# A change to a kernel

A Trainium2 kernel in raw Bass for eight cores. Each change is traced through the code before it is run; then its result is given, and at the end why.

## The inputs

From the reference program:

~~~python
D_MODEL = 1024
BATCH = 4
SEQ = 8192
DEPTH = 1
GLA_HEADS = 4
GLA_DV = D_MODEL // GLA_HEADS
GLA_DK = GLA_DV // 2
GLA_RANK = 16
GLA_TAU = 16.0
GLA_CHUNK = 64
SWA_HD = 64
SWA_HEADS = D_MODEL // SWA_HD
SWA_KV_HEADS = 2
SWA_WINDOW = 128
ROPE_DIM = SWA_HD // 4
ROPE_THETA = 500000.0
D_FF = 2816
CONV_W = 3
N_BRANCH = 2
LN_EPS = 1e-5
RMS_EPS = 1e-6
ALPHA = (2.0 * DEPTH) ** 0.25
BETA = (8.0 * DEPTH) ** -0.25
N_MOD = 6
SPLITS = (
    GLA_HEADS * GLA_DK,
    GLA_HEADS * GLA_DK,
    GLA_HEADS * GLA_DV,
    GLA_HEADS * GLA_DV,
    GLA_RANK,
    SWA_HEADS * SWA_HD,
    SWA_KV_HEADS * SWA_HD,
    SWA_KV_HEADS * SWA_HD,
    N_BRANCH * D_MODEL,
)
D_IN = sum(SPLITS)
SPLIT_POINTS = tuple(int(v) for v in np.cumsum(SPLITS)[:-1])
def setup_inputs(seed: int = 0) -> dict:
    key = jax.random.key(seed)
    ks = jax.random.split(key, 20)
    f32 = jnp.float32
    L, D = DEPTH, D_MODEL
    nrm = lambda k, shape, s: jax.random.normal(k, shape, f32) * s
    return {
        "x": nrm(ks[0], (BATCH, SEQ, D), 1.0),
        "c": nrm(ks[1], (BATCH, D), 1.0),
        "positions": jnp.broadcast_to(jnp.arange(SEQ, dtype=jnp.int32), (BATCH, SEQ)),
        "w_ada": nrm(ks[2], (L, D, N_MOD * D), 0.5 * D ** -0.5),
        "b_ada": nrm(ks[3], (L, N_MOD * D), 0.01),
        "w_in": nrm(ks[4], (L, D, D_IN), D ** -0.5),
        "gla_w_lr": nrm(ks[5], (L, GLA_RANK, GLA_HEADS * GLA_DK), GLA_RANK ** -0.5),
        "gla_b_lr": nrm(ks[6], (L, GLA_HEADS * GLA_DK), 0.01),
        "gla_norm_g": 1.0 + nrm(ks[7], (L, GLA_DV), 0.01),
        "swa_sinks": nrm(ks[8], (L, SWA_HEADS), 1.0),
        "w_o": nrm(ks[9], (L, D, D), BETA * D ** -0.5),
        "ln1_g": 1.0 + nrm(ks[10], (L, D), 0.01),
        "ln1_b": nrm(ks[11], (L, D), 0.01),
        "w_up": nrm(ks[12], (L, D, 2 * D_FF), D ** -0.5),
        "conv_w": nrm(ks[13], (L, CONV_W, 2 * D_FF), CONV_W ** -0.5),
        "conv_b": nrm(ks[14], (L, 2 * D_FF), 0.01),
        "w_down": nrm(ks[15], (L, D_FF, D), BETA * D_FF ** -0.5),
        "ln2_g": 1.0 + nrm(ks[16], (L, D), 0.01),
        "ln2_b": nrm(ks[17], (L, D), 0.01),
    }
~~~

## The kernel

This version passes the check below. Parts that the changes do not touch are left out, as marked.

~~~python
import numpy as np
from contextlib import ExitStack
import concourse.bass as bass
import concourse.mybir as mybir
from concourse.bass_utils import run_bass_kernel_spmd
F32 = mybir.dt.float32
BF16 = mybir.dt.bfloat16
I32 = mybir.dt.int32
AF = mybir.ActivationFunctionType
ALU = mybir.AluOpType
D = 1024
KC = 8
# ... lines 13 to 30 left out
class Sig:
# ... lines 32 to 35 left out
    def up(self, *event):
        self.n += 1
        self.value[event] = self.n
        return 1
    def landed(self, *event):
        self.n += 16
        self.value[event] = self.n
        return 16
    def of(self, *event):
        return self.value[event] if self.counted else 1
# ... lines 46 to 51 left out
class Region:
    def __init__(self, nc, start, end):
        self.nc, self.at, self.end = nc, start, end
    def put(self, name, shape, dt=F32):
        size = int(np.prod(shape[1:])) * (2 if dt == BF16 else 4)
        start = self.at
        self.at = (start + size + 31) // 32 * 32
        assert self.at <= self.end, (name, self.at, self.end)
        return self.nc.alloc_sbuf_tensor_at(name, list(shape), dt, offset=start)
def pre_steps(first, step):
    out = list(first)
    for g in range(NG + 1):
# ... lines 64 to 70 left out
        out += [("row", 0, i) for i in ROWS.get(g, ())]
    return out
PE_FIRST = [("mod", 0, 0)] + [("xT", 0, i) for i in range(4)]
PE_PRE = [("lra", "g", 0), ("k", "g", 0), ("z", "g", 0), ("z", "g", 1), ("kT", "b", 0), ("kT", "b", 1), ("k", "g", 1), ("z", "g", 2), ("z", "g", 3),
          ("G", "b", 0), ("G", "b", 1), ("k", "g", 2), ("G", "b", 2), ("G", "b", 3), ("k", "g", 3), ("G", "b", 4), ("G", "b", 5),
          ("xT", "n", 0), ("xT", "n", 1), ("xT", "n", 2), ("xT", "n", 3), ("xT0", "b", 0), ("G", "b", 6), ("G", "b", 7)]
ACT_FIRST = [("ln", 0, 0), ("ln", 0, 1), ("ln", 0, 2), ("ln", 0, 3), ("trig", 0, 0), ("xT", 0, 0), ("xT", 0, 2)]
ACT_PRE = [("lra", "g", 0), ("z", "g", 0), ("z", "g", 1), ("kT", "b", 0), ("kT", "b", 1), ("ln0", "b", 0), ("w", "g", 0), ("z", "g", 2), ("w", "g", 1), ("ln", "n", 0),
           ("z", "g", 3), ("w", "g", 2), ("ln", "n", 1), ("ln", "n", 2), ("w", "g", 3), ("ln", "n", 3), ("xT", "n", 0), ("xT", "n", 2)]
DVE_FIRST = [("ln", 0, 0), ("ln", 0, 1), ("ln", 0, 2), ("ln", 0, 3), ("consts", 0, 0), ("mod", 0, 0), ("xT", 0, 1), ("xT", 0, 3)]
DVE_PRE = [("ln0", "b", 0), ("ln", "n", 0), ("ln", "n", 1), ("z", "g", 0), ("z", "g", 1), ("w", "g", 0), ("G", "b", 0), ("z", "g", 2), ("G", "b", 1), ("w", "g", 1),
           ("ln", "n", 2), ("G", "b", 2), ("z", "g", 3), ("G", "b", 3), ("w", "g", 2), ("ln", "n", 3), ("G", "b", 4), ("w", "g", 3), ("G", "b", 5),
           ("xT", "n", 1), ("xT", "n", 3), ("G", "b", 6), ("G", "b", 7)]
POOL_FIRST = [("ln", 0, 0), ("ln", 0, 1), ("ln", 0, 2), ("ln", 0, 3)]
POOL_PRE = [("ln0", "b", 0), ("ln", "n", 0), ("ln", "n", 1), ("ln", "n", 2), ("ln", "n", 3), ("casts", "g", 0)]
def mix_steps(step):
    out = []
    for s in range(NSUB + 2):
# ... lines 89 to 105 stand in the diff
            ("D", 0, 0): [("S", 0, 3)]}
DVE_JOIN = {("xT", 0, 0): [("Gb", 0, 0), ("Gb", 0, 1)], ("kv", 0, 0): [("Gb", 0, 2)], ("z", 0, 0): [("GT", 0, 1), ("Gb", 0, 3)],
            ("qb", 0, 0): [("GT", 0, 3)]}
POOL_JOIN = {("kv", 0, 0): [("wo", 0, 0), ("wo", 0, 1)], ("qb", 0, 1): [("wo", 0, 2)], ("ln", 1, 0): [("wo", 0, 3)],
             ("D", 0, 0): [("wo", 0, kc) for kc in range(4, 8)]}
def joined(order, places):
    out = []
    for unit in order:
        out.append(unit)
        out += places.get(unit, ())
    return out
def ffn_order():
    out = [("ln", -1, 0), ("xT", -1, 0)]
    for s in range(4):
        out += [("ln", 0, s)] + ([("halo", 0, 0)] if s == 3 else []) + [("xT", 0, s)]
    for i in range(NTILE):
        out += [("edge", i, 0)]
        more = i + 1 < NTILE
        for p in range(22):
            out += [("up", i, p)]
# ... lines 126 to 128 left out
        if more:
            out += [("xT", i + 1, 0), ("xT", i + 1, 1)]
        for g in range(8):
            out += [("down", i, g)]
            if more and g in (0, 2):
                out += [("ln", i + 1, 2 + g // 2)]
            if more and g in (3, 5):
                out += [("xT", i + 1, 2 + g // 4)]
# ... lines 137 to 139 left out
def build():
# ... lines 141 to 171 left out
    with st:
# ... lines 173 to 175 left out
        wreg = Region(nc, SBUF_BASE, SBUF_END)
        w512 = {}
        for key in (("v", 0), ("v", 1), ("qb", 0), ("qb", 1), ("q", 0), ("k", 0), ("r", 0), ("r", 1), ("ga", 0), ("ga", 1), ("gb", 0), ("gb", 1)):
            w512[key] = wreg.put("w_%s%d" % key, [128, KC, 512], BF16)
        w_sm = wreg.put("w_sm", [128, KC, 272], BF16)
        w_o_at = wreg.at
        w_o = wreg.put("w_o_sb", [128, KC, D], BF16)
        p2_at = wreg.at
        ident_at = SBUF_END - 256
        ident_bf = Region(nc, ident_at, SBUF_END).put("ident_bf", [128, 128], BF16)
        c_start = ident_at - 11040
        creg = Region(nc, c_start, ident_at)
# ... lines 188 to 203 left out
        kT = creg.put("kT", [128, 2, 128], BF16)
# ... lines 205 to 218 left out
        c_end = creg.at
        tri, pmask, selc, freq8 = cst[:, 0:128], cst[:, 128:256], cst[:, 256:258], cst[:, 258:266]
        ADA = [(v, hh) for v in range(6) for hh in range(2)]
        slab_key = [("gb", 1), ("gb", 0), ("ga", 1), ("ga", 0), ("r", 1), ("r", 0), ("qb", 1), ("qb", 0), ("q", 0), ("v", 1), ("v", 0), ("gb", 1)]
        eps_ln, eps_rms, one_col, mhalf = small[:, 0:1], small[:, 1:2], small[:, 2:3], small[:, 3:4]
        r2 = Region(nc, p2_at, c_start)
        zt = r2.put("zt", [128, 512])
        E1 = r2.put("E1", [128, 512])
# ... lines 227 to 232 stand in the diff
        early_end = r2.at
        xr = [r2.put("xr%d" % i, [128, D]) for i in range(4)]
        own_at = r2.at
        ln_bc = r2.put("ln_bc", [128, 2, D])
        P = r2.put("P", [128, 16, 128], BF16)
        T = r2.put("T", [128, 4, 256], BF16)
        AT = r2.put("AT", [128, 4, 128], BF16)
        sq = r2.put("sq", [128, 256], BF16)
        r2.at += 512
# ... lines 242 to 248 stand in the diff
        SB = r2.put("SB", [128, D], BF16)
        qT = r2.put("qT", [128, 8, 128], BF16)
        U = r2.put("U", [128, 4, 256])
        gate1_at = r2.at
        PTc = r2.put("PTc", [128, 8, 128], BF16)
        PTp = r2.put("PTp", [128, 8, 128], BF16)
        ya = r2.put("ya", [128, D])
# ... lines 256 to 262 stand in the diff
        rowb = [r0.put("rowb%d" % i, [1, 512]) for i in range(2)]
        lraP = r0.put("lraP", [17, 512])
        kTM = r0.put("kTM", [128, 4, 512], BF16)
        r1 = Region(nc, p2_at, early_end)
        pt_ = [r1.put("pt%d" % i, [128, 512]) for i in range(2)]
        pL = [r1.put("pL%d" % i, [128, 512]) for i in range(4)]
        kout = r1.put("kout", [128, 4, 512], BF16)
        r1 = Region(nc, own_at, c_start)
        hp_at = r1.at
        hp = [r1.put("hp%d" % i, [128, 4, D], BF16) for i in range(3)]
        hTp_at = r1.at
        hTp = r1.put("hTp", [128, KC, 512], BF16)
        G = r1.put("G", [128, 4, D])
        r1 = Region(nc, hTp_at, c_start)
# ... lines 277 to 279 left out
        Gb = Region(nc, hp_at + free[1] * 8192, c_start).put("Gb", [128, 4, D], BF16)
        GT = Region(nc, hp_at + free[0] * 8192, c_start).put("GT", [128, 4, KC, 128], BF16)
        al = Region(nc, p2_at, early_end)
        cbt = al.put("cbt", [128, 384])
        al.at = p2_at + 2048
        posi = al.put("posi", [128, NSUB + 1], I32)
        al.at = p2_at + 4096
        angf, angt, angk, angkf = (al.put(n, [128, NSUB + 1, 8], dt) for n, dt in (("angf", F32), ("angt", F32), ("angk", I32), ("angkf", F32)))
        r1 = Region(nc, c_end, ident_at)
# ... lines 289 to 291 left out
        s0 = r1.put("s0", [128, 4])
# ... lines 293 to 295 left out
        r3 = Region(nc, SBUF_BASE, ident_at)
        w_up = [r3.put("w_up%d" % i, [128, KC, 512], BF16) for i in range(11)]
        w_down = r3.put("w_down_sb", [128, 22, D], BF16)
        assert r3.at <= early_end
# ... lines 300 to 317 left out
        w_col = {("k", 0): 272, ("q", 0): 784, ("v", 0): 1296, ("v", 1): 1808, ("qb", 0): 2320, ("qb", 1): 2832, ("r", 0): 3344, ("r", 1): 3856,
                 ("ga", 0): 4368, ("ga", 1): 4880, ("gb", 0): 5392, ("gb", 1): 5904}
        up_key = [("v", 0), ("v", 1), ("qb", 0), ("qb", 1), ("q", 0), ("k", 0), ("r", 0), ("r", 1), ("ga", 0), ("ga", 1), ("gb", 0)]
# ... lines 321 to 323 left out
        PE_MIX, ACT_MIX, DVE_MIX, POOL_MIX = (joined([("xT", 0, 0)] + mix_steps(step), places) for step, places in (
            (PE_STEP, PE_JOIN), (ACT_STEP, ACT_JOIN), (DVE_STEP, DVE_JOIN), (POOL_STEP, POOL_JOIN)))
        norms = [("p",) + (g * 4 + s,) for name, g, s in DVE_RUN if name == "ln"] + [("ln", 0)] + [(name, i) for name, i, a in DVE_MIX if name in ("ln", "ln1")]
# ... lines 327 to 332 left out
        for name, i, a in FFN:
            if name == "up":
                acc_uses += [("up", i, a, 0), ("up", i, a, 1)]
            elif name == "down":
                acc_uses += [("down", i, a)]
# ... lines 338 to 352 left out
        p_pre, p_mix, p_ffn = sig("p_pre"), sig("p_mix"), sig("p_ffn")
        a_silc, a_trig, a_xn, a_hTp, a_lraP, a_z, a_w, a_kTM, a_GT, a_U, a_hT, a_lra, a_v, a_kv, a_qtm, a_kqT, a_P, a_es, a_E, a_e, a_sq, \
            a_rms, a_qT, a_kT, a_sil, a_RA, a_SB, a_yT, a_h2T, a_halo, a_acc, a_gelu, a_norm = (
            sig("a_" + n) for n in ("silc", "trig", "xn", "hTp", "lraP", "z", "w", "kTM", "GT", "U", "hT", "lra", "v", "kv", "qtm", "kqT", "P",
                "es", "E", "e", "sq", "rms", "qT", "kT", "sil", "RA", "SB", "yT", "h2T", "halo", "acc", "gelu", "norm"))
        v_c, v_sc, v_ang, v_row, v_one, v_stat, v_hTp, v_ls, v_scan, v_tot, v_kout, v_s0, v_G, v_Gb, v_GT, v_hT, v_ropek, v_ropeq, v_cp, v_m, v_AT, v_U, \
            v_ein, v_qm, v_km, v_PT, v_den, v_tb, v_tb2, v_ya, v_RA, v_x, v_h2T, v_halo, v_edge, v_acc, v_dn = (
            sig("v_" + n) for n in ("c", "sc", "ang", "row", "one", "stat", "hTp", "ls", "scan", "tot", "kout", "s0", "G", "Gb", "GT", "hT", "ropek", "ropeq",
                "cp", "m", "AT", "U", "ein", "qm", "km", "PT", "den", "tb", "tb2", "ya", "RA", "x", "h2T", "halo", "edge", "acc", "dn"))
        g_init, g_rstd, g_wo, g_ktm, g_qtm, g_T, g_RA, g_y, g_aff, g_init3, g_edge, g_f, g_out = (
            sig("g_" + n) for n in ("init", "rstd", "wo", "ktm", "qtm", "T", "RA", "y", "aff", "init3", "edge", "f", "out"))
# ... lines 364 to 378 left out
        def sync_program(sy):
# ... lines 380 to 415 left out
            for g in range(NG):
# ... lines 417 to 419 left out
                for i in ROWS.get(g, ()):
# ... lines 421 to 423 left out
            sy.wait_ge(p_mix.sem, p_mix.of("kv", -1))
# ... lines 425 to 492 left out
                elif name == "out":
                    sy.wait_ge(g_out.sem, g_out.of(i, a))
                    k = 4 * i + a
                    sy.dma_start(out=out_d[k * 128:(k + 1) * 128, :], in_=xbs[k % 2][:, :]).then_inc(d_out[k % 2].sem, d_out[k % 2].landed(i, a))
                    if a < 2:
                        load_xb(i, a + 2)
# ... lines 499 to 510 stand in the diff
                freed[b] = (s, event)
                bank_of[use] = b
                return banks[b]
            def done(m, s, *event):
                m.then_inc(s.sem, s.up(*event))
            def row(i):
                bk = take("a", ("row", i), v_row, i)
# ... lines 518 to 521 left out
            def pre_xT(g, i):
                n = len(GROUPS[g])
                bkb = take("a", ("pxT", g, i), a_hTp if i % 2 == 0 else v_hTp, g, i)[:, :].bitcast(BF16)
# ... lines 525 to 530 left out
                done(m, p_pre, "xT", g, i)
            def pre_lra(g, a):
                W = 128 * len(GROUPS[g])
                bk = take("a", ("plra", g), a_lraP, g)
# ... lines 535 to 538 left out
                for kc in range(KC):
                    m = te.matmul(bk[0:16, 0:W], lhsT=w_sm[:, kc, 0:16], rhs=hTp[:, kc, 0:W], start=(kc == 0), stop=(kc == KC - 1))
                done(m, p_pre, "lra", g)
            def pre_z(g, h):
                W = 128 * len(GROUPS[g])
                bk = take("a", ("pz", g, h), v_ls, g, h)
# ... lines 545 to 549 left out
            def pre_k(g, h):
                W = 128 * len(GROUPS[g])
                bk = take("k", ("pk", g, h), v_kout, g, h)
# ... lines 553 to 557 left out
            def pre_kT(g, i):
                subs = range(2 * i, min(2 * i + 2, len(GROUPS[g])))
                bkb = take("a", ("pkT", g, i), a_kTM, g, i)[:, :].bitcast(BF16)
# ... lines 561 to 564 left out
                done(m, p_pre, "kT", g, i)
            def pre_G(g, i):
                h, half = i // 2, i % 2
                n = len(GROUPS[g])
                bk = take("a", ("G", g, i), v_G, g, i)
                te.wait_ge(a_kTM.sem, a_kTM.of(g, 1))
                for s in range(n):
                    m = te.matmul(bk[:, :], lhsT=kTM[:, s, h * 128:(h + 1) * 128], rhs=hp[g % 3][:, s, half * 512:(half + 1) * 512],
                                  start=(s == 0), stop=(s == n - 1))
                done(m, p_pre, "G", g, i)
            def kvlast(g, a):
                bk = take("a", ("kv", -1), v_ropek, -1)
                for kc in range(KC):
                    m = te.matmul(bk[:, 0:256], lhsT=hTp[:, kc, 256:384], rhs=w_sm[:, kc, 16:272], start=(kc == 0), stop=(kc == KC - 1))
                done(m, p_mix, "kv", -1)
            def GT_(g, h):
                bkb = take("k", ("GT", h), *((a_GT, h) if h % 2 == 0 else (v_GT, h)))[:, :].bitcast(BF16)
# ... lines 582 to 585 left out
            def S_(g, h):
                bk = take("k", ("S", h), a_U, h)
                s0 = a_GT if h % 2 == 0 else v_GT
                te.wait_ge(s0.sem, s0.of(h))
# ... lines 590 to 595 left out
            def mod(g, a):
                bk = take("a", ("mod",), v_one, "col")
# ... lines 598 to 600 left out
                        for kc in range(KC):
                            m = te.matmul(bk[:, 4 * i + j:4 * i + j + 1], lhsT=w512[slab_key[i]][:, kc, j * 128:(j + 1) * 128], rhs=sc_bf[:, kc:kc + 1],
                                          start=(kc == 0), stop=(kc == KC - 1))
                done(m, p_pre, "mod")
            te.wait_ge(v_sc.sem, v_sc.of())
            te.wait_ge(v_c.sem, v_c.of())
# ... lines 607 to 621 stand in the diff
            def have_w(s, key):
# ... lines 623 to 636 stand in the diff
                done(te.matmul(bk[:, :], lhsT=lraT[:, :], rhs=w_lr[:, :], start=True, stop=True), p_mix, "z", s)
            def v(s, j):
                have_w(s, ("v", j))
                proj(("v", s, j), s, w512[("v", j)], a_v, s, j)
            def qb(s, j):
                have_w(s, ("qb", j))
                proj(("qb", s, j), s, w512[("qb", j)], v_ropeq, s, j)
            def q(s, a):
                have_w(s, ("q", 0))
                proj(("q", s, 0), s, w512[("q", 0)], v_qm, s)
            def k(s, a):
                proj(("k", s, 0), s, w512[("k", 0)], v_km, s)
            def r(s, j):
                have_w(s, ("r", j))
                proj(("r", s, j), s, w512[("r", j)], a_sil, s, j)
            def ga(s, j):
                have_w(s, ("ga", j))
                proj(("ga", s, j), s, w512[("ga", j)], a_RA, s, j)
            def gb(s, j):
                have_w(s, ("gb", j))
                proj(("gb", s, j), s, w512[("gb", j)], a_SB, s, j)
            def D_(s, a):
# ... lines 659 to 677 stand in the diff
                done(m, p_mix, "A", t)
# ... lines 679 to 685 stand in the diff
                    done(m, p_mix, "U", t, i)
            def o_(t, a):
# ... lines 688 to 701 stand in the diff
                for i in range(2):
                    for g in range(2):
                        rows_ = slice(g * 64, g * 64 + 64)
                        m = te.matmul(bks[g][:, i * 256:(i + 1) * 256], lhsT=qT[rows_, 2 * u + i, :], rhs=kT[rows_, :, :].rearrange("p a k -> p (a k)"),
# ... lines 706 to 721 stand in the diff
                    at = (g * 3 + r) * 65 if r < 3 else (g * 2 + i) * 65
                    oap = (own if r < 3 else shared)[:, at:at + 65]
                    te.matmul(oap, lhsT=PTc[:, j, :], rhs=vb[:, vslot(t), g, :], start=True, stop=False)
                    m = te.matmul(oap, lhsT=PTp[:, j, :], rhs=vb[:, vslot(t - 1), g, :], start=False, stop=True)
# ... lines 726 to 748 stand in the diff
                for kc in range(KC):
                    m = te.matmul(bk[:, :], lhsT=yT[:, kc, :], rhs=w_o[:, kc, j * 512:(j + 1) * 512], start=(kc == 0), stop=(kc == KC - 1))
                done(m, p_mix, "wo", t, j)
            run_units = {"mod": mod, "xT": pre_xT, "lra": pre_lra, "z": pre_z, "k": pre_k, "kT": pre_kT, "G": pre_G, "kvlast": kvlast, "xT0": xT0}
            for name, g, a in PE_RUN:
                if name == "row":
# ... lines 755 to 757 left out
            swaT(-1, 0)
            units = {"GT": GT_, "S": S_, "xT": xT, "lra": lra, "kv": kv, "z": z, "v": v, "qb": qb, "q": q, "k": k, "r": r, "ga": ga, "gb": gb, "D": D_, "kqT": kqT_, "A": A_,
                     "U": U_, "o": o_, "sc": sc, "pt": pt, "pv": pv, "swaT": swaT, "y": y, "wo": wo}
# ... lines 761 to 763 left out
            def xT3(i, s):
                bkb = take("xt", ("xT3", i, s), *((a_h2T, i, s) if s % 2 == 0 else (v_h2T, i, s)))[:, :].bitcast(BF16)
# ... lines 766 to 768 left out
                done(m, p_ffn, "xT", i, s)
            def halo_(i, a):
                bk = take("up", ("halo",), v_halo)
# ... lines 772 to 779 left out
            def up(i, p):
# ... lines 781 to 783 left out
                for e in range(2):
                    c = 2 * p + e
                    bk = take("up", ("up", i, p, e), v_acc, i, p, e)
# ... lines 787 to 789 left out
                    done(m, p_ffn, "up", i, p, e)
            def down(i, g):
                s, half = g // 2, g % 2
                bk = take("down", ("down", i, g), v_dn, i, g, "psum")
                for kk in range(22):
# ... lines 795 to 798 left out
                    m = te.matmul(bk[:, :], lhsT=fbuf[:, kk, s * 128:(s + 1) * 128], rhs=w_down[:, kk, half * 512:(half + 1) * 512],
                                  start=(kk == 0), stop=(kk == 21))
                done(m, p_ffn, "down", i, g)
            units = {"xT": xT3, "halo": halo_, "up": up, "down": down}
# ... lines 803 to 805 left out
        def scalar_program(ac):
            def full(s, use, *event):
                ac.wait_ge(s.sem, s.of(*event))
                return banks[bank_of[use]]
            def after(s, *event):
                ac.wait_ge(s.sem, s.of(*event))
            def act(out, in_, func, s, *event, **kw):
                ac.activation(out=out, in_=in_, func=func, **kw).then_inc(s.sem, s.up(*event))
# ... lines 814 to 828 left out
            def pre_xT(g, i):
# ... lines 830 to 832 left out
                bkb = full(p_pre, ("pxT", g, i), "xT", g, i)[:, :].bitcast(BF16).rearrange("p (c t) -> p c t", c=2)
# ... lines 834 to 839 left out
            def pre_lra(g, a):
                W = 128 * len(GROUPS[g])
                bk = full(p_pre, ("plra", g), "lra", g)
# ... lines 843 to 866 left out
            def pre_kT(g, i):
                n = min(2, len(GROUPS[g]) - 2 * i)
                bkb = full(p_pre, ("pkT", g, i), "kT", g, i)[:, :].bitcast(BF16).rearrange("p (c f) -> p c f", c=2)
# ... lines 870 to 875 left out
            def S_(g, h):
                bk = full(p_pre, ("S", h), "S", h)
                act(U[:, h, :], bk[:, 0:256], AF.Copy, a_U, h)
            def kv(s, a):
                bk = full(p_mix, ("kv", s), "kv", s)
                if s < 0:
                    after(g_init, "vb")
                else:
                    if s >= 2:
                        after(p_mix, "pv", s - 2, 1)
                    after(p_mix, "kT", s - 1)
# ... lines 887 to 891 left out
            def ln(n, a):
                par = nidx[("ln", n)] % 8
                after(g_rstd, ("ln", n))
                if n:
                    after(p_mix, "xT", n - 1, 1)
# ... lines 897 to 899 left out
            def xT(n, a):
                bkb = full(p_mix, ("xT", n, 0), "xT", n, 0)[:, :].bitcast(BF16)
                if n == 0:
                    after(v_one, "col")
                if n >= 2:
                    after(p_mix, "gb", n - 2, 1)
                for kc in range(4):
                    act(hTs[n % 2][:, kc, :], bkb[:, kc * 128:(kc + 1) * 128], AF.Identity, a_hT, *((n,) if kc == 3 else (n, kc)),
                        scale=modcol[:, 1, kc:kc + 1], bias=modcol[:, 0, kc:kc + 1])
            def lra(s, a):
                bk = full(p_mix, ("lra", s), "lra", s)
                if s:
                    after(p_mix, "z", s - 1)
                act(lraT[0:16, :], bk[0:16, 0:128], AF.Copy, a_lra, s)
# ... lines 914 to 929 left out
            def kqT_(t, a):
                bkb = full(p_mix, ("kqT", t), "kqT", t)[:, :].bitcast(BF16).rearrange("p (i t) -> p i t", i=8)
                if t:
                    after(p_mix, "o", t - 1, 1)
                act(kqT[:, :, :], bkb, AF.Copy, a_kqT, t)
            def sc(t, u):
                after(v_m, t, u)
                if t and u == 0:
                    after(p_mix, "pt", t - 1, 1)
                cs = kslot(t)
                for g in range(2):
                    view = banks[bank_of[("sc", t, u, g)]][:, :].rearrange("p (i s k) -> p i s k", i=2, s=2)
                    for i in range(2):
                        h = 8 * g + 2 * u + i
                        act(P[:, h, :], view[:, i, cs, :], AF.Exp, a_P, *((t, u) if g and i else (t, u, g, i)), scale=SSCALE, bias=negm[:, h:h + 1])
                if u == 3:
                    after(v_m, t, "e")
                    act(esum[:, :], esum[:, :], AF.Exp, a_es, t)
            def qb(s, j):
# ... lines 949 to 954 stand in the diff
                if s:
                    after(v_km, s - 1)
                act(E1[:, :], bk[:, :], AF.Exp, a_E, s, 1, scale=1.0 / 16.0)
                act(E2[:, :], bk[:, :], AF.Exp, a_E, s, scale=-1.0 / 16.0)
                after(v_ein, s)
                if s:
                    after(v_U, s - 1, 3)
                act(ecol[:, :], ein[:, :], AF.Exp, a_e, s, scale=1.0 / 16.0)
            def o_(t, a):
# ... lines 964 to 973 left out
                if t:
                    after(v_ya, t - 1, 3)
# ... lines 976 to 981 left out
            def ga(s, j):
                bk = full(p_mix, ("ga", s, j), "ga", s, j)
                if s and j == 0:
                    after(v_ya, s - 1, 3)
                act(RA[:, j * 512:(j + 1) * 512], bk[:, :], AF.Tanh, a_RA, s, j, scale=0.5)
            def gb(s, j):
                bk = full(p_mix, ("gb", s, j), "gb", s, j)
# ... lines 989 to 991 left out
            def swaT(s, a):
                if s >= 0:
                    bkb = full(p_mix, ("qT", s), "qT", s)[:, :].bitcast(BF16).rearrange("p (c t) -> p c t", c=8)
                    if s:
                        after(p_mix, "sc", s - 1, 3)
                    act(qT[:, :, :], bkb, AF.Copy, a_qT, s)
                bkb = full(p_mix, ("kT", s), "kT", s)[:, :].bitcast(BF16)
                if s >= 1:
                    after(p_mix, "sc", s - 1, 3)
                act(kT[:, kslot(s), :], bkb[:, 0:128], AF.Copy, a_kT, s)
            def y(t, a):
                bkb = full(p_mix, ("y", t), "y", t)[:, :].bitcast(BF16).rearrange("p (k t) -> p k t", k=KC)
                act(yT[:, :, :], bkb, AF.Copy, a_yT, t)
            def ln1(t, a):
                par = nidx[("ln1", t)] % 8
                after(g_rstd, ("ln1", t))
                act(xr[xslot(t)][:, :], xr[xslot(t)][:, :], AF.Identity, a_norm, t, scale=rn[:, par, 1:2], bias=rn[:, par, 2:3])
            run_units = {"ln": pre_ln, "trig": trig, "xT": pre_xT, "lra": pre_lra, "z": pre_z, "w": pre_k, "kT": pre_kT, "ln0": ln0}
            for name, g, a in ACT_RUN:
                if name == "kvlast":
                    kv(-1, 0)
                elif name in run_units:
                    run_units[name](g, a)
            swaT(-1, 0)
            units = {"GT": GT_, "S": S_, "ln": ln, "xT": xT, "lra": lra, "kv": kv, "z": z, "v": v, "kqT": kqT_, "sc": sc, "qb": qb, "D": D_, "o": o_, "r": r, "ga": ga, "gb": gb,
                     "swaT": swaT, "y": y, "ln1": ln1}
# ... lines 1018 to 1021 left out
            def norm3(key, dst, src, s, *event):
                par = nidx3[key] % 2
                after(g_rstd, key)
                act(dst, src, AF.Identity, s, *event, scale=rn3[:, par, 1:2], bias=rn3[:, par, 2:3])
            def ln3_(i, s):
                k = lidx3[("ln", i, s)]
                if k >= 2:
                    after(p_ffn, "xT", *ln3s[k - 2][1:])
                norm3(("ln", i, s), xn3[k % 2][:, :], xas[k % 2][:, :], a_xn, i, s)
            def xT3(i, s):
                if s % 2:
                    return
                bkb = full(p_ffn, ("xT3", i, s), "xT", i, s)[:, :].bitcast(BF16)
# ... lines 1035 to 1037 left out
                if i >= 1:
                    after(p_ffn, "up", i - 1, 21, 1)
# ... lines 1040 to 1043 left out
            def acc_free(key):
                k = aidx[key]
                if k >= len(acc):
                    u = acc_uses[k - len(acc)]
                    if u[0] == "up":
# ... lines 1049 to 1052 left out
            def gelu(i, p):
                a = acc[aidx[("up", i, p, 0)] % len(acc)]
                after(g_edge, i, p, 0)
                act(a[:, :], a[:, :], AF.Gelu, a_gelu, i, p)
            def up(i, p):
                for e in range(2):
                    c = 2 * p + e
                    bk = full(p_ffn, ("up", i, p, e), "up", i, p, e)
# ... lines 1061 to 1065 left out
                    a = acc_free(("up", i, p, e))
# ... lines 1067 to 1072 left out
            units = {"ln": ln3_, "xT": xT3, "up": up, "last": gelu, "out": out}
# ... lines 1074 to 1076 left out
        def vector_program(ve):
            def full(s, use, *event):
                ve.wait_ge(s.sem, s.of(*event))
                return banks[bank_of[use]]
            def after(s, *event):
                ve.wait_ge(s.sem, s.of(*event))
            def done(m, s, *event):
                m.then_inc(s.sem, s.up(*event))
# ... lines 1085 to 1135 left out
            def norm(key, x, st_, mv_, index, keys):
                par, depth = index[key] % 2, mv_.shape[1]
                for half in range(2):
                    m = ve.bn_stats(out=st_[:, par, half, :], in_=x[:, half * 512:(half + 1) * 512])
                done(m, v_stat, key, "half")
                if index[key] >= depth:
                    after(g_rstd, keys[index[key] - depth])
                after(v_stat, key, "half")
# ... lines 1144 to 1189 left out
            def pre_G(g, i):
                h, half = i // 2, i % 2
# ... lines 1192 to 1219 left out
            def kv(s, a):
# ... lines 1221 to 1234 left out
            def xT(n, a):
# ... lines 1236 to 1248 left out
            def sc(t, u):
# ... lines 1250 to 1292 left out
            def qb(s, j):
# ... lines 1294 to 1329 left out
            def pt(t, i):
# ... lines 1331 to 1339 left out
            def pv(t, i):
# ... lines 1341 to 1345 left out
                for piece, pick in (((0, slice(0, 3)),), ((1, slice(4, 7)), (2, slice(3, 8, 4))))[i]:
# ... lines 1347 to 1355 left out
                    done(ve.tensor_tensor(out=tb[:, :].rearrange("p (g h d) -> p g h d", g=2, d=64)[:, :, pick, :], in0=e4[:, :, :, 0:64],
                                          in1=heads(rden).unsqueeze(3).to_broadcast([128, 2, n, 64]), op=ALU.mult), v_tb, t, piece)
                if i == 1:
                    after(a_SB, t, 1)
                    after(v_tb, t, 2)
                    done(ve.scalar_tensor_tensor(out=tb[:, :], in0=SB[:, :], scalar=1.0, in1=tb[:, :], op0=ALU.add, op1=ALU.mult), v_tb2, t)
            def ga(s, j):
# ... lines 1363 to 1366 left out
            def wo(t, j):
                bk = full(p_mix, ("wo", t, j), "wo", t, j)
                x = xr[xslot(t)][:, j * 512:(j + 1) * 512]
                done(ve.scalar_tensor_tensor(out=x, in0=x, scalar=float(ALPHA), in1=bk[:, :], op0=ALU.mult, op1=ALU.add), v_x, t, j)
            def ln1(t, a):
                after(v_x, t, 1)
                norm(("ln1", t), xr[xslot(t)], stats, mv, nidx, norms)
            run_units = {"ln": pre_ln, "consts": consts, "mod": mod, "xT": pre_xT, "z": pre_z, "w": pre_k, "G": pre_G, "ln0": ln0}
            for name, g, a in DVE_RUN:
                if name == "row":
                    row(a)
                elif name == "kvlast":
                    kv(-1, 0)
                elif name in run_units:
                    run_units[name](g, a)
            units = {"Gb": Gb_, "GT": GT_, "ln": ln, "xT": xT, "kv": kv, "z": z, "sc": sc, "A": A_, "U": U_, "qb": qb, "D": D_, "q": q, "k": k, "o": o_, "pt": pt, "pv": pv,
                     "ga": ga, "wo": wo, "ln1": ln1}
# ... lines 1384 to 1391 left out
            def xT3(i, s):
# ... lines 1393 to 1397 left out
                bkb = full(p_ffn, ("xT3", i, s), "xT", i, s)[:, :].bitcast(BF16)
# ... lines 1399 to 1402 left out
                if i >= 1:
                    after(p_ffn, "up", i - 1, 21, 1)
# ... lines 1405 to 1426 left out
            def up(i, p):
                for e in range(2):
                    c = 2 * p + e
                    a = acc[aidx[("up", i, p, e)] % len(acc)]
                    bk = banks[bank_of[("up", i, p, e)]]
# ... lines 1432 to 1437 left out
            def down(i, g):
                s, half = g // 2, g % 2
                x = xbs[(4 * i + s) % 2][:, half * 512:(half + 1) * 512]
                key = ("down", i, g)
                k_ = aidx[key]
                u = acc_uses[k_ - len(acc)]
                if u[0] == "up":
# ... lines 1445 to 1448 left out
                bk = full(p_ffn, ("down", i, g), "down", i, g)
                done(ve.tensor_tensor(out=tmp[:, :], in0=bk[:, :], in1=gate2[:, half * 512:(half + 1) * 512], op=ALU.mult), v_dn, i, g, "psum")
                if half == 0:
# ... lines 1452 to 1457 left out
            units = {"ln": ln3_, "xT": xT3, "halo": halo_, "edge": edge_, "up": up, "down": down, "out": out}
# ... lines 1459 to 1461 left out
        def pool_program(po):
            def after(s, *event):
                po.wait_ge(s.sem, s.of(*event))
            def done(m, s, *event):
                m.then_inc(s.sem, s.up(*event))
# ... lines 1467 to 1477 left out
            cast(w_sm, 0, 272, d_wsm)
# ... lines 1479 to 1490 left out
            def rstd(key, mv_, rn_, eps, half, index, keys, last_use):
# ... lines 1492 to 1497 left out
                done(po.tensor_tensor(out=rn_[:, par, 1:2], in0=rn_[:, par, 0:1], in1=half, op=ALU.pow), g_rstd, key, 1)
# ... lines 1499 to 1501 left out
            def used(key):
# ... lines 1503 to 1506 left out
                return {"p": (a_xn, u[1] - NPRE), "ln": (a_xn, u[1]), "ln1": (a_norm, u[1])}[u[0]]
# ... lines 1508 to 1516 left out
            def rope_k(s):
                after(v_ropek, s)
                kv3 = ktm[:, :].rearrange("p (g d) -> p g d", g=2)
                if s >= 0:
                    after(p_mix, "kT", s - 1)
                po.tensor_tensor(out=kv3[:, :, 0:8], in0=rt1[:, 0:2, 0, :], in1=rt2[:, 0:2, 1, :], op=ALU.subtract)
                done(po.tensor_tensor(out=kv3[:, :, 8:16], in0=rt1[:, 0:2, 1, :], in1=rt2[:, 0:2, 0, :], op=ALU.add), g_ktm, s)
            def casts_in(g, a):
                if g == 1:
                    after(p_pre, "row", 3)
                    slab(11)
                    weights(("ga", 0), ("ga", 1), ("gb", 0))
                elif g == 2:
                    after(p_pre, "row", 7)
                    weights(("r", 0), ("r", 1), ("qb", 0), ("qb", 1))
# ... lines 1532 to 1534 left out
                elif g == 4:
                    after(p_pre, "row", 11)
                    weights(("gb", 1))
# ... lines 1538 to 1545 left out
                    rstd(("ln", 0), mv, rn, eps_ln, mhalf, nidx, norms, used(("ln", 0)))
            def ln(n, a):
                rstd(("ln", n), mv, rn, eps_ln, mhalf, nidx, norms, used(("ln", n)))
            def kv(s, a):
                rope_k(s)
            def qb(s, j):
                if j == 1:
# ... lines 1553 to 1558 stand in the diff
                after(a_e, s)
                if s:
                    after(p_mix, "o", s - 1, 1)
                for h in range(4):
                    if s == 0:
                        after(a_U, 3)
                    elif s == 1:
                        after(v_U, 0, h, "flag")
                    else:
                        after(v_U, s - 1, h)
                    m = po.tensor_scalar(out=T[:, h, :], in0=U[:, h, :], scalar1=ecol[:, h:h + 1], scalar2=None, op0=ALU.mult)
                done(m, g_T, s)
            def ga(s, j):
# ... lines 1572 to 1575 left out
            def y(t, a):
                after(v_ya, t, 3)
# ... lines 1578 to 1581 left out
            def ln1(t, a):
                rstd(("ln1", t), mv, rn, eps_ln, mhalf, nidx, norms, used(("ln1", t)))
# ... lines 1584 to 1590 left out
            def wo(zero, kc):
# ... lines 1592 to 1595 left out
            units = {"wo": wo, "ln": ln, "kv": kv, "qb": qb, "D": T_, "ga": ga, "y": y, "ln1": ln1}
            casts = [(s_up[i * 128:(i + 1) * 128, :], w_up_d[i * 128:(i + 1) * 128, :], d_cast_up) for i in range(8)]
            casts += [(s_down[i * 256:(i + 1) * 256, :], w_down_d[i * 256:(i + 1) * 256, :], d_cast_down) for i in range(11)]
            for name, s, a in POOL_MIX:
                if name in units:
                    units[name](s, a)
                if name == "ln1" and s < len(casts):
# ... lines 1603 to 1609 left out
            def product(i, p):
                ag, av = (acc[aidx[("up", i, p, e)] % len(acc)] for e in range(2))
                if p == 0 and i:
                    after(p_ffn, "down", i - 1, 7)
# ... lines 1614 to 1616 left out
            def up(i, p):
                if p == 0:
                    after(v_edge, i)
                for e in range(2):
                    a = acc[aidx[("up", i, p, e)] % len(acc)]
# ... lines 1622 to 1632 left out
            units = {"ln": ln3_, "up": up, "last": product, "out": out}
# ... lines 1634 to 1659 left out
def host_inputs(x, c, positions, w_ada, b_ada, w_in, gla_w_lr, gla_b_lr, gla_norm_g, swa_sinks,
# ... lines 1661 to 1664 left out
    qa, ka, va, ra, lra, qb, kb, vb, gates = np.split(w_in, sp, axis=1)
    qb = np.concatenate([np.concatenate([qb[:, 64 * h:64 * h + 64], qb[:, 64 * (h + 8):64 * (h + 8) + 64]], axis=1) for h in range(8)], axis=1)
    w_all = np.ascontiguousarray(np.concatenate([lra, kb, vb, ka, qa, va, qb, ra, gates], axis=1))
# ... lines 1668 to 1700 left out
def kernel(x, c, positions, w_ada, b_ada, w_in, gla_w_lr, gla_b_lr, gla_norm_g, swa_sinks,
           w_o, ln1_g, ln1_b, w_up, conv_w, conv_b, w_down, ln2_g, ln2_b):
    B, S, _ = x.shape
    half = S // 2
    core_map = [(b, hf * half) for b in range(B) for hf in range(2)]
# ... lines 1706 to 1711 left out
    for i, (b, start) in enumerate(core_map):
        out[b, start:start + half] = np.asarray(res.results[i]["out"], np.float32)
    return out
~~~

## The check

Each version is built for the chip and then run in the instruction-level simulator with its race detector on. The run must end, and the outputs must be finite and agree with the reference within bounds. A version can fail by a data race, a semaphore race, a deadlock, NaN or inf, wrong values, a read of memory that it has not written, or a refusal by the build. The simulator fills memory that was never written with NaN and refuses most reads of bytes that still belong to an earlier tile.

## Change 1, to the kernel above

~~~diff
--- before.py
+++ after.py
@@ -89,17 +89,17 @@
         runs = {"s": s, "t": s - 1, "w": s - 2, "n": s + 1}
         out += [(name, runs[run], a) for name, run, a in step if 0 <= runs[run] < NSUB]
     return out
-PE_STEP = [("lra", "s", 0), ("kv", "s", 0), ("sc", "t", 0), ("wo", "w", 0), ("wo", "w", 1), ("sc", "t", 1), ("v", "s", 0), ("kqT", "t", 0), ("z", "s", 0),
-           ("v", "s", 1), ("A", "t", 0), ("U", "t", 0), ("sc", "t", 2), ("qb", "s", 0), ("qb", "s", 1), ("pt", "t", 0), ("D", "s", 0), ("sc", "t", 3),
-           ("o", "t", 0), ("q", "s", 0), ("pv", "t", 0), ("k", "s", 0), ("r", "s", 0), ("pt", "t", 1), ("r", "s", 1), ("swaT", "s", 0), ("ga", "s", 0),
-           ("pv", "t", 1), ("ga", "s", 1), ("xT", "n", 0), ("gb", "s", 0), ("gb", "s", 1), ("y", "t", 0)]
-ACT_STEP = [("lra", "s", 0), ("kv", "s", 0), ("sc", "t", 0), ("v", "s", 0), ("sc", "t", 1), ("kqT", "t", 0), ("z", "s", 0), ("v", "s", 1), ("ln1", "w", 0),
-            ("sc", "t", 2), ("qb", "s", 0), ("qb", "s", 1), ("D", "s", 0), ("sc", "t", 3), ("o", "t", 0), ("ln", "n", 0), ("r", "s", 0), ("r", "s", 1),
+PE_STEP = [("kqT", "t", 0), ("lra", "s", 0), ("sc", "t", 0), ("wo", "w", 0), ("kv", "s", 0), ("A", "t", 0), ("wo", "w", 1), ("U", "t", 0), ("sc", "t", 1),
+           ("v", "s", 0), ("z", "s", 0), ("v", "s", 1), ("sc", "t", 2), ("o", "t", 0), ("qb", "s", 0), ("qb", "s", 1), ("pt", "t", 0), ("D", "s", 0),
+           ("sc", "t", 3), ("q", "s", 0), ("k", "s", 0), ("pv", "t", 0), ("r", "s", 0), ("pt", "t", 1), ("r", "s", 1), ("pv", "t", 1), ("swaT", "s", 0),
+           ("ga", "s", 0), ("ga", "s", 1), ("xT", "n", 0), ("gb", "s", 0), ("gb", "s", 1), ("y", "t", 0)]
+ACT_STEP = [("kqT", "t", 0), ("lra", "s", 0), ("sc", "t", 0), ("kv", "s", 0), ("v", "s", 0), ("sc", "t", 1), ("z", "s", 0), ("v", "s", 1), ("ln1", "w", 0),
+            ("sc", "t", 2), ("qb", "s", 0), ("qb", "s", 1), ("o", "t", 0), ("D", "s", 0), ("sc", "t", 3), ("ln", "n", 0), ("r", "s", 0), ("r", "s", 1),
             ("swaT", "s", 0), ("ga", "s", 0), ("ga", "s", 1), ("xT", "n", 0), ("gb", "s", 0), ("gb", "s", 1), ("y", "t", 0)]
-DVE_STEP = [("sc", "t", 0), ("kv", "s", 0), ("wo", "w", 0), ("wo", "w", 1), ("sc", "t", 1), ("ln1", "w", 0), ("A", "t", 0), ("z", "s", 0), ("U", "t", 0),
-            ("sc", "t", 2), ("qb", "s", 0), ("qb", "s", 1), ("D", "s", 0), ("pt", "t", 0), ("ln", "n", 0), ("sc", "t", 3), ("q", "s", 0), ("o", "t", 0),
-            ("k", "s", 0), ("pv", "t", 0), ("pt", "t", 1), ("pv", "t", 1), ("ga", "s", 1), ("xT", "n", 0)]
-POOL_STEP = [("kv", "s", 0), ("ln1", "w", 0), ("qb", "s", 1), ("ln", "n", 0), ("D", "s", 0), ("y", "t", 0), ("ga", "s", 1)]
+DVE_STEP = [("sc", "t", 0), ("wo", "w", 0), ("kv", "s", 0), ("A", "t", 0), ("wo", "w", 1), ("sc", "t", 1), ("U", "t", 0), ("ln1", "w", 0), ("sc", "t", 2),
+            ("z", "s", 0), ("ln", "n", 0), ("qb", "s", 0), ("pt", "t", 0), ("qb", "s", 1), ("D", "s", 0), ("sc", "t", 3), ("o", "t", 0), ("q", "s", 0),
+            ("k", "s", 0), ("pv", "t", 0), ("pt", "t", 1), ("pv", "t", 1), ("xT", "n", 0), ("ga", "s", 1)]
+POOL_STEP = [("kv", "s", 0), ("ln1", "w", 0), ("ln", "n", 0), ("qb", "s", 1), ("D", "s", 0), ("y", "t", 0), ("ga", "s", 1)]
 PE_JOIN = {("v", 0, 0): [("GT", 0, 0)], ("v", 0, 1): [("GT", 0, 1)], ("qb", 0, 0): [("S", 0, 0), ("GT", 0, 2)], ("qb", 0, 1): [("S", 0, 1), ("GT", 0, 3)],
            ("D", 0, 0): [("S", 0, 2)], ("q", 0, 0): [("S", 0, 3)]}
 ACT_JOIN = {("z", 0, 0): [("GT", 0, 0)], ("v", 0, 1): [("S", 0, 0)], ("qb", 0, 0): [("GT", 0, 2), ("S", 0, 1)], ("qb", 0, 1): [("S", 0, 2)],
@@ -227,6 +227,7 @@
         E2 = r2.put("E2", [128, 512])
         xn = r2.put("xn", [128, D], BF16)
         hTs = [r2.put("hT%d" % i, [128, KC, 128], BF16) for i in range(2)]
+        qtm_at = r2.at
         qtm = r2.put("qtm", [128, 16, 64], BF16)
         rt1 = r2.put("rt1", [128, 16, 2, 8])
         rt2 = r2.put("rt2", [128, 16, 2, 8])
@@ -242,7 +243,6 @@
         va = [r2.put("va%d" % i, [128, D], BF16) for i in range(2)]
         qm = r2.put("qm", [128, 512], BF16)
         km = r2.put("km", [128, 512], BF16)
-        kqT_at = r2.at
         kqT = r2.put("kqT", [128, 8, 128], BF16)
         sil = r2.put("sil", [128, D], BF16)
         RA = r2.put("RA", [128, D], BF16)
@@ -256,7 +256,7 @@
         tb = r2.put("tb", [128, D])
         ktm = r2.put("ktm", [128, 128], BF16)
         ybf = Region(nc, p2_at, early_end).put("ybf", [128, D], BF16)
-        yT = Region(nc, kqT_at, c_start).put("yT", [128, KC, 128], BF16)
+        yT = Region(nc, qtm_at, early_end).put("yT", [128, KC, 128], BF16)
         gate1 = Region(nc, gate1_at, c_start).put("gate1", [128, D])
         stage = [ya, tb]
         r0 = Region(nc, w_o_at, w_o_at + 16384)
@@ -499,12 +499,15 @@
             for k in (4 * NTILE - 2, 4 * NTILE - 1):
                 sy.wait_ge(d_out[k % 2].sem, d_out[k % 2].of(k // 4, k % 4))
         def tensor_program(te):
-            rings = {"a": (0, 1, 2, 3), "k": (4, 5, 6, 7), "proj": (0, 1, 2), "att": (3, 4, 5, 6, 7), "up": (0, 1, 2, 3), "down": (4, 5), "xt": (6, 7)}
+            rings = {"a": (0, 1, 2, 3), "k": (4, 5, 6, 7), "proj": (1, 2, 3), "up": (0, 1, 2, 3), "down": (4, 5), "xt": (6, 7)}
             turn, freed = {}, {}
             def take(ring, use, s, *event):
-                i = turn.get(ring, 0)
-                turn[ring] = i + 1
-                b = rings[ring][i % len(rings[ring])]
+                if type(ring) is int:
+                    b = ring
+                else:
+                    i = turn.get(ring, 0)
+                    turn[ring] = i + 1
+                    b = rings[ring][i % len(rings[ring])]
                 if b in freed:
                     s0, event0 = freed[b]
                     te.wait_ge(s0.sem, s0.of(*event0))
@@ -607,15 +610,15 @@
             def xT(n, a):
                 te.wait_ge(a_xn.sem, a_xn.of(n))
                 for half in range(2):
-                    bkb = take("proj" if n else "att", ("xT", n, half), *((a_hT, n) if half == 0 else (v_hT, n)))[:, :].bitcast(BF16)
+                    bkb = take("proj" if n else 6 + half, ("xT", n, half), *((a_hT, n) if half == 0 else (v_hT, n)))[:, :].bitcast(BF16)
                     for c in range(4):
                         kc = half * 4 + c
                         m = te.transpose(bkb[:, c * 128:(c + 1) * 128], xn[:, kc * 128:(kc + 1) * 128], ident_bf[:, :])
                     done(m, p_mix, "xT", n, half)
             def xT0(g, a):
                 xT(0, 0)
-            def proj(use, s, rhs, s0, *event):
-                bk = take("proj", use, s0, *event)
+            def proj(use, s, rhs, s0, *event, ring="proj"):
+                bk = take(ring, use, s0, *event)
                 for kc in range(KC):
                     m = te.matmul(bk[:, 0:rhs.shape[2]], lhsT=hTs[s % 2][:, kc, :], rhs=rhs[:, kc, :], start=(kc == 0), stop=(kc == KC - 1))
                 done(m, p_mix, *use)
@@ -623,14 +626,14 @@
                 if s == 0:
                     te.wait_ge(d_w[key].sem, d_w[key].of())
             def lra(s, a):
-                bk = take("proj", ("lra", s), a_lra, s)
+                bk = take(0, ("lra", s), a_lra, s)
                 te.wait_ge(a_hT.sem, a_hT.of(s))
                 te.wait_ge(v_hT.sem, v_hT.of(s))
                 for kc in range(KC):
                     m = te.matmul(bk[0:16, 0:128], lhsT=w_sm[:, kc, 0:16], rhs=hTs[s % 2][:, kc, :], start=(kc == 0), stop=(kc == KC - 1))
                 done(m, p_mix, "lra", s)
             def kv(s, a):
-                proj(("kv", s), s, w_sm[:, :, 16:272], v_ropek, s)
+                proj(("kv", s), s, w_sm[:, :, 16:272], v_ropek, s, ring=0)
             def z(s, a):
                 bk = take("proj", ("z", s), v_ls, s)
                 te.wait_ge(a_lra.sem, a_lra.of(s))
@@ -659,19 +662,19 @@
                 bk = take("proj", ("D", s), a_E, s)
                 te.wait_ge(v_ls.sem, v_ls.of(s))
                 done(te.matmul(bk[:, :], lhsT=tri, rhs=zt[:, :], start=True, stop=True), p_mix, "D", s, 0)
-                bk = take("proj", ("Lc", s), v_ein, s)
+                bk = take(0, ("Lc", s), v_ein, s)
                 for h in range(4):
                     m = te.matmul(bk[:, 2 * h:2 * h + 2], lhsT=zt[:, h * 128:(h + 1) * 128], rhs=selc, start=True, stop=True)
                 done(m, p_mix, "D", s, 1)
             def kqT_(t, a):
-                bkb = take("att", ("kqT", t), a_kqT, t)[:, :].bitcast(BF16)
+                bkb = take(6, ("kqT", t), a_kqT, t)[:, :].bitcast(BF16)
                 te.wait_ge(v_km.sem, v_km.of(t))
                 for i in range(8):
                     src = (km if i < 4 else qm)[:, (i % 4) * 128:(i % 4 + 1) * 128]
                     m = te.transpose(bkb[:, i * 128:(i + 1) * 128], src, ident_bf[:, :])
                 done(m, p_mix, "kqT", t)
             def A_(t, a):
-                bk = take("att", ("A", t), v_AT, t)
+                bk = take(7, ("A", t), v_AT, t)
                 te.wait_ge(a_kqT.sem, a_kqT.of(t))
                 for h in range(4):
                     m = te.matmul(bk[:, h * 128:(h + 1) * 128], lhsT=kqT[:, h, :], rhs=kqT[:, 4 + h, :], start=True, stop=True)
@@ -679,7 +682,7 @@
             def U_(t, a):
                 te.wait_ge(a_v.sem, a_v.of(t, 1))
                 for i in range(2):
-                    bk = take("att", ("U", t, i), v_U, t, 2 * i + 1)
+                    bk = take(4 + i, ("U", t, i), v_U, t, 2 * i + 1)
                     for h in (2 * i, 2 * i + 1):
                         m = te.matmul(bk[:, (h % 2) * 256:(h % 2) * 256 + 256], lhsT=km[:, h * 128:(h + 1) * 128],
                                       rhs=va[t % 2][:, h * 256:(h + 1) * 256], start=True, stop=True)
@@ -688,14 +691,14 @@
                 te.wait_ge(v_AT.sem, v_AT.of(t))
                 te.wait_ge(g_T.sem, g_T.of(t))
                 for i in range(2):
-                    bk = take("att", ("o", t, i), v_ya, t, 2 * i + 1)
+                    bk = take(6 + i, ("o", t, i), v_ya, t, 2 * i + 1)
                     for h in (2 * i, 2 * i + 1):
                         oap = bk[:, (h % 2) * 256:(h % 2) * 256 + 256]
                         te.matmul(oap, lhsT=AT[:, h, :], rhs=va[t % 2][:, h * 256:(h + 1) * 256], start=True, stop=False)
                         m = te.matmul(oap, lhsT=kqT[:, 4 + h, :], rhs=T[:, h, :], start=False, stop=True)
                     done(m, p_mix, "o", t, i)
             def sc(t, u):
-                bks = [take("att", ("sc", t, u, g), a_P, t, u) for g in range(2)]
+                bks = [take(4 + 2 * (u % 2) + g, ("sc", t, u, g), a_P, t, u) for g in range(2)]
                 if u == 0:
                     te.wait_ge(a_qT.sem, a_qT.of(t))
                     te.wait_ge(a_kT.sem, a_kT.of(t))
@@ -706,16 +709,16 @@
                                       start=True, stop=True)
                 done(m, p_mix, "sc", t, u)
             def pt(t, i):
-                bkb = take("att", ("pt", t, i), v_PT, t, i)[:, :].bitcast(BF16)
+                bkb = take(4 + 2 * i, ("pt", t, i), v_PT, t, i)[:, :].bitcast(BF16)
                 te.wait_ge(a_P.sem, a_P.of(t, 2 * i + 1))
                 for j in range(8):
                     m = te.transpose(bkb[:, j * 128:(j + 1) * 128], P[:, pt_head(i, j), :], ident_bf[:, :])
                 done(m, p_mix, "pt", t, i)
             def pv(t, i):
                 te.wait_ge(v_PT.sem, v_PT.of(t, i))
-                own = take("att", ("pv", t, i), v_tb, t, i)
+                own = take(4 + 3 * i, ("pv", t, i), v_tb, t, i)
                 if i == 0:
-                    take("att", ("pv", t, 2), v_tb, t, 2)
+                    take(5, ("pv", t, 2), v_tb, t, 2)
                 shared = banks[bank_of[("pv", t, 2)]]
                 for j in range(8):
                     g, r = j // 4, j % 4
@@ -726,23 +729,23 @@
                 done(m, p_mix, "pv", t, i)
             def swaT(s, a):
                 if s >= 0:
-                    bkb = take("att", ("qT", s), a_qT, s)[:, :].bitcast(BF16)
+                    bkb = take(6, ("qT", s), a_qT, s)[:, :].bitcast(BF16)
                     te.wait_ge(g_qtm.sem, g_qtm.of(s))
                     te.wait_ge(a_qtm.sem, a_qtm.of(s, 1))
                     for c in range(8):
                         m = te.transpose(bkb[:, c * 128:(c + 1) * 128], qtm[:, 2 * c:2 * c + 2, :].rearrange("p a d -> p (a d)"), ident_bf[:, :])
                     done(m, p_mix, "qT", s)
-                bkb = take("att", ("kT", s), a_kT, s)[:, :].bitcast(BF16)
+                bkb = take(0, ("kT", s), a_kT, s)[:, :].bitcast(BF16)
                 te.wait_ge(g_ktm.sem, g_ktm.of(s))
                 done(te.transpose(bkb[:, 0:128], ktm[:, :], ident_bf[:, :]), p_mix, "kT", s)
             def y(t, a):
-                bkb = take("att", ("y", t), a_yT, t)[:, :].bitcast(BF16)
+                bkb = take(4, ("y", t), a_yT, t)[:, :].bitcast(BF16)
                 te.wait_ge(g_y.sem, g_y.of(t))
                 for kc in range(KC):
                     m = te.transpose(bkb[:, kc * 128:(kc + 1) * 128], ybf[:, kc * 128:(kc + 1) * 128], ident_bf[:, :])
                 done(m, p_mix, "y", t)
             def wo(t, j):
-                bk = take("att", ("wo", t, j), v_x, t, j)
+                bk = take("proj", ("wo", t, j), v_x, t, j)
                 te.wait_ge(a_yT.sem, a_yT.of(t))
                 if t == 0 and j == 0:
                     te.wait_ge(g_wo.sem, g_wo.of(KC - 1))
@@ -949,6 +952,8 @@
                 bk = full(p_mix, ("qb", s, j), "qb", s, j)
                 if s and j == 0:
                     after(p_mix, "qT", s - 1)
+                if s >= 2 and j == 0:
+                    after(p_mix, "wo", s - 2, 1)
                 act(qtm[:, 8 * j:8 * j + 8, 16:64], bk[:, :].rearrange("p (h d) -> p h d", d=64)[:, :, 16:64], AF.Copy, a_qtm, s, j)
             def D_(s, a):
                 bk = full(p_mix, ("D", s), "D", s, 0)
@@ -1553,6 +1558,8 @@
                     after(v_ropeq, s, 1)
                     if s:
                         after(p_mix, "qT", s - 1)
+                    if s >= 2:
+                        after(p_mix, "wo", s - 2, 1)
                     po.tensor_tensor(out=qtm[:, :, 0:8], in0=rt1[:, :, 0, :], in1=rt2[:, :, 1, :], op=ALU.subtract)
                     done(po.tensor_tensor(out=qtm[:, :, 8:16], in0=rt1[:, :, 1, :], in1=rt2[:, :, 0, :], op=ALU.add), g_qtm, s)
             def T_(s, a):
~~~

### Trace

1. Hunks, in order.
   - Step lists: `PE_STEP`, `ACT_STEP`, `DVE_STEP` and `POOL_STEP` are reordered. On PE, `kqT` moves to the front and `o` moves before `qb`, `D` and `sc 3`. On ACT, `o` moves before `D` and `sc 3`. On DVE, `sc 3` still precedes `o`.
   - SBUF: `qtm_at` is added, `kqT_at` is dropped, and `yT` moves onto `qtm`.
   - PSUM rings: "proj" becomes banks (1, 2, 3), "att" is removed, and `take` accepts a fixed bank number.
   - `xT(0)` uses banks 6 and 7. `proj` gains `ring`. `lra`, `kv` and `Lc` use bank 0.
   - `kqT` uses 6, `A` 7, `U` 4 and 5, `o` 6 and 7. `sc` uses `4 + 2*(u%2) + g`, `pt` 4 and 6, `pv` 4 and 7 with 5 shared.
   - `swaT` uses 6 for qT and 0 for kT, `y` uses 4, and `wo` joins "proj".
   - ACT `qb` and Pool `qb` gain a wait on `("wo", s-2, 1)`.

2. `yT` on `qtm`. `qtm` is 16*64*2 = 2048 bytes and `yT` is 8*128*2 = 2048 bytes, so the two cover the same bytes exactly. Both sit below `early_end`, so no space total changes.
   - Can `y(t)` overwrite `qtm` too soon? In step s, qT(s) is transposed by `swaT` before PE runs `y(s-1)`. ACT `y` waits `full(p_mix, ("y", t), "y", t)`, a later count of `p_mix` than qT(s). Matmuls complete in program order by the Trainium skill's TensorE page, so qT(s) has finished reading. `swaT` itself waited on `g_qtm` and `a_qtm`, which covers both writers.
   - Can the next `qb` overwrite `yT`? In step s, `wo(s-2, 1)` reads `yT` for the last time. ACT at j == 0 has `after(p_mix, "wo", s - 2, 1)`, and Pool has the same wait before its two writes. For s = 2 that is `wo(0, 1)`. For s = 0 and 1 no `wo` has run. After the last `qb`, no later `qb` can overwrite `yT`.
   - These waits cannot hold up PE, because `wo 1` comes before `qb` in `PE_STEP`. The alias closes.

3. The fixed-bank `take`. With an int, `b = ring`. The wait `te.wait_ge(s0.sem, s0.of(*event0))` still uses `freed[b]`, and `freed[b] = (s, event)` records the new release. So every reuse of a bank, whichever ring named it, makes PE wait for the previous user's release. Overwriting a live bank is ruled out by that line. The cost is that each release must be reachable before the new use, so the engine orders have to be checked against each other.

4. Ring "proj" over one full step: wo0, wo1, v0, z, v1, qb0, qb1, D, q, k, r0, r1, ga0, ga1, xT0, xT1, gb0, gb1. That is 18 takes, each waiting on the use three back.
   - z waits `v_x(w, 0)`: DVE `wo 0` is second in its list.
   - v1 waits `v_x(w, 1)`: DVE `wo 1` waits only on PE `wo 1`, already issued.
   - qb1 waits `v_ls(s)`: DVE `z` follows `sc 2`, and PE has issued both by then.
   - q waits `v_ropeq(s, 0)`, k waits `v_ropeq(s, 1)`: DVE `qb 0` and `qb 1` precede `sc 3`.
   - r0 waits `a_E(s)`, and ga0 waits `v_km(s)`, which comes from an earlier unit.
   
   Nothing circular appears inside this ring.

5. Bank 0: lra, kv, Lc, kT. The releases are `a_lra`, `v_ropek`, `v_ein` and `a_kT`. ACT `lra` is second in its list, and DVE `kv` is third, after `wo 0`. kT(s) waits `v_ein(s)`, and DVE `D` comes well before PE `swaT`. No cycle through this bank.

6. Banks 4 to 7 at the first step where run "t" exists: s = 1, t = 0.
   - `kqT(0)` takes 6, released by `a_kqT`, the first ACT unit.
   - `sc(0, 0)` takes 4 and 5, released by `a_P(0, 0)`.
   - `A(0)` takes 7, released by `v_AT(0)`. DVE `A` precedes DVE `sc 1`.
   - `U(0)` takes 4 and 5 after `a_P(0, 0)`.
   - `sc(0, 1)` takes 6 and 7 after `a_kqT(0)` and `v_AT(0)`. Both are reachable.
   - `sc(0, 2)` takes 4 and 5 after `v_U(0, 1)` and `v_U(0, 3)`. DVE `U` precedes DVE `sc 2`.
   - `o(0)` takes 6 and 7 after `a_P(0, 1)`, and records `freed[6] = (v_ya, (0, 1))` and `freed[7] = (v_ya, (0, 3))`.
   - `qb` and `D` use "proj" and bank 0, and `pt(0, 0)` takes 4. None of these touches 6 or 7.
   - `sc(0, 3)` takes `4 + 2*(3 % 2) + g`, which is 6 and 7.

7. Question: can `v_ya(0, 1)` and `v_ya(0, 3)` arrive before PE issues `sc(0, 3)`? The PE program must pass those two waits before the score matmuls and before `done(m, p_mix, "sc", t, u)`.
   - `v_ya` belongs to the vector engine. The consumer of the `o` banks there is unit `o`.
   - `DVE_STEP` reads `("D", "s", 0), ("sc", "t", 3), ("o", "t", 0)`, so `sc 3` is in front of `o` in the DVE stream.
   - DVE `sc(0, 3)` produces `v_m(0, 3)` from the score banks, on which ACT `sc` waits with `after(v_m, t, u)`. It needs PE's `sc(0, 3)`.
   - The cycle: PE `sc(0, 3)` waits on `v_ya`; `v_ya` comes from DVE `o(0)`; DVE `o(0)` sits behind DVE `sc(0, 3)`; and that waits on PE `sc(0, 3)`.

8. Testing that cycle. The bodies of DVE `sc` and DVE `o` are left out. Could `v_ya` be raised elsewhere, earlier on DVE? Between PE's `o` and `sc 3`, the DVE units are `z`, `ln`, `qb`, `pt` and `D`. Their printed signals are `v_ls`, `v_stat`, `v_ropeq`, `v_PT` and `v_ein`. ACT `ga` waits `v_ya(s-1, 3)` before rewriting `RA`, and Pool `y` waits `v_ya(t, 3)` as the finished output, both consistent with unit `o`. `pv` and `ga` come even later on DVE. In the old lists PE issued `sc 3` before `o`, in agreement with DVE. The new PE list turns that pair round while the DVE list keeps it. VectorE is strict FIFO by the Trainium skill, so `o` cannot pass the blocked `sc 3`.

9. Remaining places. ACT runs `o` before `sc 3`, which agrees with PE and does not break the cycle. `pt(t, 1)` on 6 waits for `a_P(t, 3)`, and `pv 1` on 7 likewise; both lie behind the stall. `xT(0)` on 6 and 7 waits on the last "k" uses through `freed`. DVE `ga 1` after `xT` closes: PE `xT` needs only `a_RA(s, 0)`, `a_sil` and `a_xn`.

10. Weighing. The `yT` alias and the "proj" ring are guarded. The PE/DVE disagreement over `o` and `sc 3` on banks 6 and 7 is certain on every schedule and is met in step s = 1, before any output. No race was found ahead of it. The forecast is a hang: PE stands at the wait for `v_ya(0, 1)` and DVE stands at `sc(0, 3)`. The one reservation is that the DVE bodies are unseen.

Verdict before the run: it deadlocks (chance of passing: 5 in 100).

### Result

The version deadlocked.

~~~text
DeadlockException: Deadlock detected!
simulate(): machine quiescent with 5 timeline(s) still parked — deadlock:
  Core 0: DVE waits for PE, PE waits for DVE.
  Core 0: DVE is stuck at I-25008 (EventSemaphore, just before kernel.py:1262): p_mix (Sem165) is 44 and must be >= 45. PE I-2135 (Matmult, kernel.py:708) would add 1, but comes 5 instructions after I-2130, where PE is stuck; 1211 more instructions would add to it.
  Core 0: PE is stuck at I-2130 (EventSemaphore, just before kernel.py:708): v_ya (Sem229) is 0 and must be >= 2. DVE I-25021 (TensorScalarPtr, kernel.py:1333) would add 1, but comes 13 instructions after I-25008, where DVE is stuck; 131 more instructions would add to it.
  Core 0: SP is stuck at I-35746 (EventSemaphore, just before kernel.py:441): g_aff (Sem245) is 0 and must be >= 2. PL I-32409 (TensorTensor, kernel.py:1595) would add 1, but comes 19 instructions after I-32390, where PL is stuck; 65 more instructions would add to it.
  Core 0: ACT is stuck at I-18316 (EventSemaphore, just before kernel.py:816): v_m (Sem219) is 3 and must be >= 4. DVE I-25016 (TensorScalarPtr, kernel.py:1271) would add 1, but comes 8 instructions after I-25008, where DVE is stuck; 161 more instructions would add to it.
  Core 0: PL is stuck at I-32390 (EventSemaphore, just before kernel.py:1588): v_ya (Sem229) is 0 and must be >= 4. DVE I-25021 (TensorScalarPtr, kernel.py:1333) would add 1, but comes 13 instructions after I-25008, where DVE is stuck; 131 more instructions would add to it.
~~~

## Why change 1 failed

Another version passed the same check. Against the failing version:

~~~diff
--- before.py
+++ after.py
@@ -698,7 +698,7 @@
                         m = te.matmul(oap, lhsT=kqT[:, 4 + h, :], rhs=T[:, h, :], start=False, stop=True)
                     done(m, p_mix, "o", t, i)
             def sc(t, u):
-                bks = [take(4 + 2 * (u % 2) + g, ("sc", t, u, g), a_P, t, u) for g in range(2)]
+                bks = [take((6 if u == 1 else 4) + g, ("sc", t, u, g), a_P, t, u) for g in range(2)]
                 if u == 0:
                     te.wait_ge(a_qT.sem, a_qT.of(t))
                     te.wait_ge(a_kT.sem, a_kT.of(t))
@@ -709,16 +709,16 @@
                                       start=True, stop=True)
                 done(m, p_mix, "sc", t, u)
             def pt(t, i):
-                bkb = take(4 + 2 * i, ("pt", t, i), v_PT, t, i)[:, :].bitcast(BF16)
+                bkb = take(4, ("pt", t, i), v_PT, t, i)[:, :].bitcast(BF16)
                 te.wait_ge(a_P.sem, a_P.of(t, 2 * i + 1))
                 for j in range(8):
                     m = te.transpose(bkb[:, j * 128:(j + 1) * 128], P[:, pt_head(i, j), :], ident_bf[:, :])
                 done(m, p_mix, "pt", t, i)
             def pv(t, i):
                 te.wait_ge(v_PT.sem, v_PT.of(t, i))
-                own = take(4 + 3 * i, ("pv", t, i), v_tb, t, i)
+                own = take(6 - i, ("pv", t, i), v_tb, t, i)
                 if i == 0:
-                    take(5, ("pv", t, 2), v_tb, t, 2)
+                    take(7, ("pv", t, 2), v_tb, t, 2)
                 shared = banks[bank_of[("pv", t, 2)]]
                 for j in range(8):
                     g, r = j // 4, j % 4
~~~

The rule comes from the code: `take` makes PE wait for the release in `freed[b]`, and DVE runs its units in list order.

In step s = 1, t = 0, `o` takes banks 6 and 7 and records releases `v_ya` (0, 1) and (0, 3). The changed PE list then issues `sc` 3, whose `4 + 2 * (u % 2) + g` also gives 6 and 7. Bank 6 needs `v_ya` 2, bank 7 needs 4. `DVE_STEP` keeps `("sc", "t", 3), ("o", "t", 0)`, so DVE waits for `p_mix` 45, five instructions past PE's stop, while the DVE instruction shown raising `v_ya`, I-25021, comes thirteen after its own. The message names this PE–DVE cycle; ACT at `v_m` 4 and Pool at `v_ya` 4 are likely downstream.

Formerly PE issued `sc` 3 before `o`, in DVE's order.

`(6 if u == 1 else 4) + g` moves `sc` 3 to banks 4 and 5. Bank 4 was freed by `pt(0, 0)`, released by `v_PT`, and DVE runs that unit before `sc` 3; bank 5 by `a_P(0, 2)`. The wait on `v_ya` leaves `sc` 3 and passes to `pv` 0, which now takes banks 6 and 7 and which DVE runs after `o`: a cure, with waits still guarding each reuse.

A chip would hang too (not run). The Trainium skill's tensor page has matmuls in program order and VectorE strict FIFO, and its hang page lists unsatisfiable waits.

The trace in hindsight. The forecast was right. Step 7 decided it, on the bank map of step 6: `sc(0, 3)` on 6 and 7 behind `o`, with DVE holding `sc 3` before `o`. Recounted: the 18 "proj" takes, the 2048-byte `yT` alias, and `v_ya` (0, 1) as value 2. Step 8 rested on the left-out DVE bodies of `sc` and `o`; the message settles that doubt, with `v_ya` still 0 and I-25021 thirteen instructions behind the stuck wait. PE's stop at `>= 2` also confirms step 10's place.

To carry over. When a change reorders per-engine unit lists and pins PSUM banks by number, list for each bank its successive users in the producer's order, and check that the engine releasing each user runs that unit before any unit waiting on the next user of the bank.
